# A change to a kernel

A Trainium2 kernel in raw Bass. Each change is traced through the code before it is run; then its result is given, and at the end why.

## The inputs

From the reference program:

~~~python
D_MODEL = 1024
BATCH = 1
SEQ = 256
DEPTH = 2
N_MIXERS = 2
N_POOL_GROUPS = 4
POOL_GROUP = D_MODEL // N_POOL_GROUPS
POOL_WINDOWS = (2, 4, 8, 16)
N_HEADS = 16
QK_NOPE = 64
QK_ROPE = 32
V_HEAD = 64
Q_LORA = D_MODEL // 4
KV_LORA = D_MODEL // 8
ROPE_THETA = 10000.0
D_FF = 11 * D_MODEL // 4
Q_BLOCK = 128
EPS = 1e-6
N_MOD = 9
N_POOL_LAYERS = (DEPTH + 1) // 2
N_MLA_LAYERS = DEPTH // 2
ATTN_SCALE = (QK_NOPE + QK_ROPE) ** -0.5
DEPTH_2 = 1
N_HEADS_A = 8
N_KV_HEADS_A = 2
HEAD_DIM_A = 64
IDX_HEADS = 8
IDX_DIM = 64
TOPK_MAX = 256
CONV_CH = 512
CONV_WIDTH = 31
N_MEM = 256
MEM_HEADS = 4
MEM_HEAD_DIM = 128
N_BRANCHES = 3
N_GROUPS = 4
EXPERTS_PER_GROUP = 8
N_EXPERTS = N_GROUPS * EXPERTS_PER_GROUP
TOP_K_INNER = 2
D_FF_EXPERT = 256
IN_COLS = sum(SPLIT_SIZES)
_drawn_inputs = setup_inputs
def setup_inputs(seed=0):
    out = dict(first_inputs(seed))
    for name, value in second_inputs(seed + 1).items():
        if name != "x":
            out[name + "_2"] = value
    return out
def setup_inputs(seed=0):
    import zlib
    import numpy as np
    out = dict(_drawn_inputs(seed))
    spreads = {}
    factors = {'pool_b': 2.883,
     'mla_q_norm': 4.269,
     'g_mix_2': 3.305,
     'b_gate_2': 8.0,
     'g_qa_2': 8.0,
     'g_ka_2': 8.0,
     'g_idx_k_2': 5.437,
     'conv_b_2': 8.0,
     'ln_g_2': 15.05,
     'ln_b_2': 37.712,
     'g_mem_2': 8.0,
     'g_qm_2': 8.0,
     'g_km_2': 8.0,
     'b_rg_2': 64.0,
     'b_re_2': 58.167,
     'g_ffn_2': 7.681}
    for name, (base, spread) in spreads.items():
        noise = np.random.default_rng([zlib.crc32(name.encode()), seed]).standard_normal(out[name].shape)
        drawn = base * np.exp(spread * noise) if base else spread * noise
        out[name] = __import__('jax').numpy.asarray(drawn.astype(out[name].dtype))
    for name, factor in factors.items():
        out[name] = (out[name] * factor).astype(out[name].dtype)
    return out
~~~

## The kernel

This version passes the check below. Parts that the changes do not touch are left out, as marked.

~~~python
from contextlib import ExitStack
import numpy as np
import concourse.bass as bass
from concourse import mybir
F32 = mybir.dt.float32
F32R = mybir.dt.float32r
I32 = mybir.dt.int32
AF = mybir.ActivationFunctionType
ALU = mybir.AluOpType
AX_X = mybir.AxisListType.X
P = 128
T = 2
S = 256
D = 1024
# ... lines 15 to 46 left out
    def put(self, *name):
        self.n += 1
        if name:
            self.same(*name)
        return 1
# ... lines 52 to 71 left out
        self.later, self.rate, self.after = Later(), 1.5, None
        self.holder = {}
    def wait_ge(self, sem, value):
        if value > self.top.get(sem.name, 0):
            self.e.wait_ge(sem, value)
            self.top[sem.name] = value
    def own(self):
        self.wait_ge(self.sem, self.values.n)
# ... lines 80 to 82 left out
        if bank in self.holder:
# ... lines 84 to 176 left out
def build(nc, I, out_ap):
    ctx = ExitStack()
    with ctx:
# ... lines 180 to 183 left out
        pe_done, act_done, dve_done = sem("pe_done"), sem("act_done"), sem("dve_done")
        tp, ta, tv = Values(), Values(), Values()
        PS = ctx.enter_context(nc.psum_tensor("banks", [P, 8, 512], F32))
# ... lines 187 to 195 left out
        G = [Gs[:, i, :] for i in range(3)]
# ... lines 197 to 207 left out
        st = sb("st", [P, 278])
# ... lines 209 to 221 left out
        def ypsum2(t):
            return PS[:, 2 * t:2 * t + 2, :].rearrange("p a b -> p (a b)")
# ... lines 224 to 236 left out
        xn = Arena()(T, D)
        xf = xn.rearrange("p a b -> p (a b)")
        XN_END = T * D
        dgx = [xn[:, 0, t * P:(t + 1) * P] for t in range(T)]
# ... lines 241 to 245 left out
        stk0, stk1, stk2 = G[2][0:8, 256:384], G[2][0:96, 0:128], G[2][0:48, 128:256]
# ... lines 247 to 261 left out
        mrow = xn
# ... lines 263 to 273 left out
        pT4 = [G[0][:, 0:512], G[0][:, 512:1024]]
# ... lines 275 to 293 left out
        gm = [G[1].rearrange("p (t n) -> p t n", t=T), ca]
        gc = QK.rearrange("p t a b -> p (t a b)")[:, 0:2048].rearrange("p (c t n) -> p c t n", c=2, t=T)
        yc = G[0].rearrange("p (k n) -> p k n", n=S)
        ht = G[2]
# ... lines 298 to 316 left out
        gx = xn
# ... lines 318 to 419 left out
        def tile_products(pe, u, kk, n, k, t, lhi, llo, ready, banks, s0, s1, cols=None):
# ... lines 421 to 437 left out
        def linear(pe, key, K, lhi, llo, ready, banks, first=True, last=True, mid=None, tiles=T, done=None,
                   by_tile=False, mid_k=None):
# ... lines 440 to 457 left out
        def linear_by_tile(pe, key, held, k0, K, lhi, llo, ready, banks, begin=True, mid=None, done=None,
                           mid_at=None):
# ... lines 460 to 535 left out
        def ada_end_dve(dve, a, b):
# ... lines 537 to 539 left out
            if kind == 2:
                g = G[s % 3][:, half * 512:half * 512 + 512]
                dve.wait_ge(loaded(f"G{s}"), 16)
# ... lines 543 to 629 left out
        def squares_act(act, dst, src, *name, junk=full[:, :, :].rearrange("p a b -> p (a b)")):
            act.own()
            act.e.activation(junk, src, AF.Square, accum_out=dst).then_inc(act_done, ta.put(*name))
        def diag_act(act, q, wait_x, **kw):
            for t in range(T):
                wait_x(t)
                squares_act(act, st[:, 4 + t:5 + t], x[:, t, :], "xsq", q, t, **kw)
# ... lines 637 to 705 left out
            if s:
                turn_pe(pe, s, KD, lambda t, k: x[:, t, k * P:(k + 1) * P],
                        lambda: pe.wait_ge(dve_done, tv("dg", s, 1)), bk=turn_banks(s), diag=True, last=("tf",))
        def pre_act(act, s):
            act.later.flush()
            if s:
                diag_act(act, s, lambda t: act.wait_ge(dve_done, tv("x", s - 1, t)))
                silu_table_act(act)
                v_act(act)
                scaled_act(act, s, KD, hh)
        def pre_dve(dve, s):
            dve.later.flush()
            if s:
                v_dve(dve)
                diag_dve(dve, s)
                dve.end = main_units
                split_low(dve, dve.unit_at)
                scaled_dve(dve, s, KD, hh, hl, *modulated(s), bk=turn_banks(s))
        def post_act(act, s, *name):
            act.wait_ge(loaded("sum4"), 16)
            act.e.activation(st[:, 258:259], sum4[:, 0:1], AF.Sqrt).then_inc(act_done, ta.put())
            act.wait_ge(pe_done, tp(*name))
            squares_act(act, st[:, 4:5], ypsum2(0), "sq", s, 0)
            act.wait_ge(dve_done, tv("mul", s, 1))
            squares_act(act, st[:, 5:6], ypsum2(1), "sq", s, 1)
            rstd_act(act, ("post", s), st[:, 4:6], D)
        def post_dve(dve, s, weight, *name):
            dve.wait_ge(pe_done, tp(*name))
            dve.own()
            dve.e.tensor_tensor(xn[:, 1, :], ypsum2(1), G[s % 3], ALU.mult).then_inc(dve_done, tv.put("mul", s, 1))
            dve.wait_ge(act_done, ta("sq", s, 0))
            dve.e.tensor_tensor(xn[:, 0, :], ypsum2(0), G[s % 3], ALU.mult).then_inc(dve_done, tv.put("mul", s, 0))
            dve.wait_ge(act_done, ta("sq", s, 1))
            update_dve(dve, s, weight)
        def update_dve(dve, s, weight):
            rstd_dve(dve, ("post", s), st[:, 6:8], st[:, 4:6], D, weight)
            dve.own()
            for t in range(T):
                dve.e.scalar_tensor_tensor(x[:, t, :], xn[:, t, :], st[:, 6 + t:7 + t], x[:, t, :], ALU.mult,
                                           ALU.add).then_inc(dve_done, tv.put("x", s, t))
        def modulated(q):
            return lambda k: ab[:, q, 0, k:k + 1], lambda k: ab[:, q, 1, k:k + 1]
        def edge_frees(pe, s):
            for t in range(T):
                for b in YB[t]:
                    pe.frees(b, dve_done, tv, "x", s, t)
        def y_frees(pe, *name):
            for t in range(T):
                for b in YB[t]:
                    pe.frees(b, dve_done, tv, *name)
        y_junk = AR[:, XN_END:XN_END + D]
        EDGE_BANKS = (4, 5, 6, 7)
        def edge_part(t, g):
            return full[:, g // 2, (g % 2) * 256:(g % 2) * 256 + 256].rearrange("p (k n) -> p k n", n=P)
        def edge_columns(buf, t, g):
            return buf[:, 2 * g:2 * g + 2, t * P:(t + 1) * P]
        def edge_turn_pe(pe, q, t):
            pe.wait_ge(dve_done, tv("dg", q, t))
            for g in range(4):
                b = EDGE_BANKS[g]
                pe.take(b)
                for k in (2 * g, 2 * g + 1):
                    mm = pe.e.matmul(PB[b][:, (k % 2) * P:(k % 2 + 1) * P], x[:, t, k * P:(k + 1) * P], dgx[t],
                                     start=True, stop=True)
                mm.then_inc(pe_done, tp.put("T", q, t, g))
                pe.frees(b, dve_done, tv, "tf", q, t, g)
        def edge_ready(pe, q):
            return lambda k, t: pe.wait_ge(dve_done, tv("tl", q, t, k // 2))
        def edge_pe(pe, s, q, key, banks, done):
            keep_busy(pe, EDGE_BANKS[3], 16)
            edge_turn_pe(pe, q, 0)
            linear_by_tile(pe, key, 4, 0, KD, lh, ll, edge_ready(pe, q), banks,
                           mid=lambda: edge_turn_pe(pe, q, 1), mid_at=3, done=done)
        def edge_act(act, s, q, key, silu, more=True):
            def high(t, g):
                act.wait_ge(dve_done, tv("tf", q, t, g))
                act.e.activation(edge_columns(hh, t, g), edge_part(t, g), AF.Copy).then_inc(
                    act_done, ta.put("th", q, t, g))
            def x_root(t):
                rstd_act(act, ("diag", q, t), st[:, 104 + t:105 + t], D, o=2 + t)
# ... lines 786 to 797 stand in the diff
            squares_act(act, st[:, 105:106], x[:, 1, :], junk=xn[:, 1, :])
            x_root(1)
            for t in range(T):
                for g in range(2 - 2 * t, 4):
                    high(t, g)
                if t == 0 and silu:
                    silu_table_act(act)
            held_act(act, key, 4)
            if more:
                split_high(act, act.unit_at + NUNIT - 2)
        def edge_dve(dve, s, q, key, weight, scale, bias, more=True):
            def scaled(t, g):
                b = EDGE_BANKS[g]
                dve.wait_ge(pe_done, tp("T", q, t, g))
                dve.own()
                for k in (2 * g, 2 * g + 1):
                    dve.e.tensor_scalar(edge_part(t, g)[:, k % 2, :], PB[b][:, (k % 2) * P:(k % 2 + 1) * P], scale(k),
                                        bias(k), ALU.mult, ALU.add).then_inc(dve_done, tv.put())
                tv.same("tf", q, t, g)
            def low(t, g):
                dve.wait_ge(act_done, ta("th", q, t, g))
                dve.e.tensor_tensor(edge_columns(hl, t, g), edge_part(t, g), edge_columns(hh, t, g).bitcast(F32),
                                    ALU.subtract).then_inc(dve_done, tv.put("tl", q, t, g))
            def update(t):
                dve.own()
                dve.e.scalar_tensor_tensor(x[:, t, :], xn[:, t, :], st[:, 102 + t:103 + t], x[:, t, :], ALU.mult,
                                           ALU.add).then_inc(dve_done, tv.put("x", s, t))
            def x_rstd(t):
                rstd_dve(dve, ("diag", q, t), st[:, 106 + t:107 + t], st[:, 104 + t:105 + t], D, o=2 + t)
                dve.own()
# ... lines 828 to 836 stand in the diff
            y_rstd(0)
            update(0)
            y_gain(1)
            x_rstd(0)
            y_rstd(1)
            scaled(0, 0)
            scaled(0, 1)
            low(0, 0)
            update(1)
            low(0, 1)
            scaled(0, 2)
            scaled(0, 3)
            low(0, 2)
            x_rstd(1)
            low(0, 3)
            scaled(1, 0)
            scaled(1, 1)
            low(1, 0)
            scaled(1, 2)
            low(1, 1)
            scaled(1, 3)
            low(1, 2)
            low(1, 3)
            held_dve(dve, key, 4)
            if more:
                split_low(dve, dve.unit_at + NUNIT - 2)
        def up_banks(b):
            return AB if b else (YB[0][0], YB[0][1])
        def ffn_pe(pe, q, nb, up, down, ready, between, tail=None, begun=False, edge=False):
            def spread(b):
                pe.wait_ge(dve_done, tv("ug", q, b, 1))
                pe.take(6)
                for f in range(2):
                    for t in range(T):
                        mm = pe.e.transpose(PB[6][:, f * S + t * P:f * S + (t + 1) * P],
                                            ug[b % 2][:, t, f * P:(f + 1) * P], ident[:, :])
                mm.then_inc(pe_done, tp.put("gT", q, b))
                pe.frees(6, dve_done, tv, "gl", q, b)
            def outp(b, mid=None):
                n = b % 2
                if edge and b == nb - 1:
                    linear_by_tile(pe, down(b), 2, 0, 2, lambda k, t: gT_h[n][:, k, t * P:(t + 1) * P],
                                   lambda k, t: gT_l[n][:, k, t * P:(t + 1) * P],
                                   lambda k, t: pe.wait_ge(dve_done, tv("gl", q, b)), YB, begin=False, done=("y", q))
                    return
                linear(pe, down(b), 2, lambda k, t: gT_h[n][:, k, t * P:(t + 1) * P],
                       lambda k, t: gT_l[n][:, k, t * P:(t + 1) * P],
                       lambda k, t: pe.wait_ge(dve_done, tv("gl", q, b)), YB, first=(b == 0), last=(b == nb - 1),
                       mid=mid, done=("out", q, b))
            for b in range(nb):
                hb = up_banks(b)
                if b or not begun:
                    linear(pe, up(b), KD, lh, ll, ready, [[hb[0]], [hb[1]]],
                           mid=(lambda b=b: spread(b - 1)) if b else None, done=("h", q, b))
                for t in range(T):
                    pe.frees(hb[t], dve_done, tv, "ug", q, b, t)
                if b:
                    outp(b - 1, mid=(lambda: spread(nb - 1)) if b == nb - 1 else None)
                between(b)
            if tail is not None:
                tail()
            outp(nb - 1)
        def ffn_act(act, q, nb, up, down, between, tail=None, begun=False, edge=False):
            def spread(b):
                act.wait_ge(pe_done, tp("gT", q, b))
                if b >= 2:
                    act.wait_ge(pe_done, tp("out", q, b - 2))
                act.e.activation(gT_h[b % 2][:, :, :], PB[6][:, :].rearrange("p (a b) -> p a b", b=S),
                                 AF.Copy).then_inc(act_done, ta.put("gh", q, b))
            for b in range(nb):
                if b or not begun:
                    units_act(act, up(b), KD, mid=(lambda b=b: spread(b - 1)) if b else None)
                    act.wait_ge(pe_done, tp("h", q, b))
                if b:
                    act.wait_ge(dve_done, tv("ug", q, b - 1, 1))
                for t in range(T):
                    if b == 0 and begun:
                        act.wait_ge(pe_done, tp("h", q, 0, t))
                    act.e.activation(sg[:, t, :], PB[up_banks(b)[t]][:, 0:256], AF.Silu).then_inc(
                        act_done, ta.put("silu", q, b, t))
# ... lines 917 to 1054 left out
        def start_act(act):
            act.wait_ge(pe_done, tp("cT"))
            act.e.activation(sc[:, :], PB[7][:, 0:8], AF.Silu).then_inc(act_done, ta.put("sc"))
            diag_act(act, 0, lambda t: act.wait_ge(loaded(f"x{t}"), 16), junk=x_junk)
# ... lines 1059 to 1100 left out
        def mem_norm_act(act):
            yield 0.5
            act.wait_ge(loaded("mem"), 16)
            squares_act(act, st[:, 8:9], mrow[:, 0, :], junk=mem_junk)
            yield 0.5
            squares_act(act, st[:, 9:10], mrow[:, 1, :], "memsq", junk=mem_junk)
# ... lines 1107 to 1414 left out
        MLA = Heads("mla", 16, 96, 64, lambda h, t: qrv[:, t, h, :], lambda h, t: krv[:, t, h, :], 1,
                    lambda c, h: vr[:, c, h * 64:(h + 1) * 64],
                    lambda t: xn[:, t, :].rearrange("p (h d) -> p h d", d=64), 96 ** -0.5, pr4, pT4, 1.6)
# ... lines 1418 to 1424 left out
        def xn_part(t, k):
            return xn[:, t, k * P:(k + 1) * P]
# ... lines 1427 to 1585 left out
        NORMS = {"ki": (lambda t: QK[:, t, 10:11, :], 1, 64, in_two(ht), st[:, 20:22], st[:, 22:24], 1.0),
                 "qa": (lambda t: QK[:, t, 0:10, :], 10, 64, (G[0], G[1]), st[:, 20:40], qa_rr, 0.125),
                 "qm": (lambda t: QM[:, t, :, :], 4, 128, in_two(G[0]), st[:, 108:116], qm_rr, 128 ** -0.5),
# ... lines 1589 to 2209 left out
        def route_act(act):
            act.e.activation(st[:, 258:259], sum4[:, 0:1], AF.Sqrt).then_inc(act_done, ta.put())
            for t in range(T):
                act.wait_ge(dve_done, tv("x", 6, t))
                squares_act(act, st[:, 4 + t:5 + t], x[:, t, :], "xsq", "moe", t)
# ... lines 2215 to 2566 left out
        def dense_dve(dve):
# ... lines 2568 to 2571 left out
            for t in range(T):
                dve.e.tensor_tensor(x[:, t, :], x[:, t, :], ypsum2(t), ALU.add).then_inc(
# ... lines 2574 to 2632 left out
        def gpsimd(e):
# ... lines 2634 to 2636 left out
            def gate_norm(s):
                load(f"G{s}", G[s % 3], I["norm_g"][s // 3, 2 * (s % 3) + 1:2 * (s % 3) + 2, :].to_broadcast([P, D]))
# ... lines 2639 to 2765 left out
~~~

## The check

Each version is built for the chip and then run in the instruction-level simulator with its race detector on. The run must end, and the outputs must be finite and agree with the reference within bounds. A version can fail by a data race, a semaphore race, a deadlock, NaN or inf, wrong values, a read of memory that it has not written, or a refusal by the build. The simulator fills memory that was never written with NaN and refuses most reads of bytes that still belong to an earlier tile. The race detector takes semaphore waits and drains, with what follows from them, as order. Queue order serves between TensorE's matmuls and transposes, except in the row-tile case below; on another engine it does not order a compute instruction's write after an earlier compute instruction's read, whatever the distance. It also counts as data races, when nothing orders them, two engines on one PSUM bank and 32-partition quadrant, reads included; two matmuls from different row tiles of one tiling mode into one bank and quadrant; and two Pool instructions in which different Q7 cores both read or both write the same 16 partitions, the cores being counted from each operand's start partition. A wait on an engine's compute instruction covers its earlier compute instructions. Most reads of SBUF or PSUM bytes last written under another tensor's name are refused, padding included.

## Change 1, to the kernel above

~~~diff
--- before.py
+++ after.py
@@ -786,12 +786,16 @@
             act.wait_ge(loaded("sum4"), 16)
             act.e.activation(st[:, 258:259], sum4[:, 0:1], AF.Sqrt).then_inc(act_done, ta.put())
             for t in range(T):
-                act.wait_ge(pe_done, tp("y", s, t))
+                if t == 0:
+                    act.wait_ge(pe_done, tp("y", s, t))
+                else:
+                    act.wait_ge(dve_done, tv("yg", s, t))
                 squares_act(act, st[:, 100 + t:101 + t], ypsum2(t), "sq", s, t, junk=y_junk)
                 rstd_act(act, ("post", s, t), st[:, 100 + t:101 + t], D, o=t)
-            act.wait_ge(dve_done, tv("x", s, 0))
-            squares_act(act, st[:, 104:105], x[:, 0, :], junk=xn[:, 0, :])
-            x_root(0)
+                if t == 0:
+                    act.wait_ge(dve_done, tv("x", s, 0))
+                    squares_act(act, st[:, 104:105], x[:, 0, :], junk=xn[:, 0, :])
+                    x_root(0)
             high(0, 0)
             high(0, 1)
             act.wait_ge(dve_done, tv("x", s, 1))
@@ -828,9 +832,12 @@
                 dve.e.tensor_scalar(dgx[t], ident[:, :], st[:, 106 + t:107 + t], None, ALU.mult).then_inc(
                     dve_done, tv.put("dg", q, t))
             def y_gain(t):
-                dve.wait_ge(act_done, ta("sq", s, t))
+                if t == 0:
+                    dve.wait_ge(act_done, ta("sq", s, t))
+                else:
+                    dve.wait_ge(pe_done, tp("y", s, t))
                 dve.own()
-                dve.e.tensor_tensor(xn[:, t, :], ypsum2(t), G[s % 3], ALU.mult).then_inc(dve_done, tv.put())
+                dve.e.tensor_tensor(xn[:, t, :], ypsum2(t), G[s % 3], ALU.mult).then_inc(dve_done, tv.put("yg", s, t))
             def y_rstd(t):
                 rstd_dve(dve, ("post", s, t), st[:, 102 + t:103 + t], st[:, 100 + t:101 + t], D, weight, o=t)
             y_gain(0)
~~~

### Trace

1. The hunks, in order.
   - `edge_act`, first loop: for t=1 the wait on `pe_done` at `("y", s, 1)` becomes a wait on `dve_done` at `("yg", s, 1)`. For t=0 nothing changes before `squares_act`.
   - `edge_act`, same loop: the wait on `("x", s, 0)`, the square of `x[:, 0, :]` (junk `xn[:, 0, :]`, sum `st[:, 104]`) and `x_root(0)` move ahead of the ScalarE work on `ypsum2(1)` (banks 2, 3, junk `y_junk`, sum `st[:, 101]`).
   - `edge_dve`, `y_gain`: t=1 waits on `pe_done` at `("y", s, 1)` instead of `act_done` at `("sq", s, 1)`. The increment, previously unnamed, is named `("yg", s, t)`. The count of increments stays the same.

2. ScalarE order by hand. Wait y0; square banks 0-1 ("sq" 0); root post 0; wait x0; square x0; root diag 0; wait yg1; square banks 2-3 ("sq" 1); root post 1; `high(0, 0)`; `high(0, 1)`; wait x1; square x1; `x_root(1)`; remaining `high` calls.
   VectorE order. `y_gain(0)` (waits sq0); `y_rstd(0)` (needs post 0); `update(0)` gives x0; `y_gain(1)` (waits PE y1) gives yg1; `x_rstd(0)` (needs diag 0) gives dg0; `y_rstd(1)` (needs post 1); `scaled(0, 0)`, and so on.

3. Can these two queues wait in a circle? ScalarE stops at x0, which needs only sq0 and post 0, both already issued. It then stops at yg1, which needs x0's predecessors and PE y1. VectorE at `x_rstd(0)` needs diag 0, which ScalarE issues before it waits for yg1. VectorE at `y_rstd(1)` needs post 1, which ScalarE issues after yg1, and VectorE has passed that point. `high(0, 0)` needs tf, which follows `y_rstd(1)`, so post 1 must precede `high` on ScalarE, and it does. No cycle between the two.

4. Does PE y1 depend on something VectorE or ScalarE now issues later? VectorE formerly stopped in the same `y_gain(1)` for sq1, and sq1 itself stood behind PE y1, so its dependence on y1 sits at the same program position. ScalarE now waits for x0 first. x0 needs PE y0, and `update(0)` formerly also preceded VectorE's need for y1. PE tile 1 would have to need a ScalarE instruction after post 0 for a cycle, but ScalarE formerly stopped for y1 at exactly that point. The circle does not exist.

5. The counts. The new name sits on a `tv.put` that was already there, so every later `dve_done` value is unchanged. On VectorE the waits on `act_done` run sq0, post0, diag0, post1, which matches the new issue order on ScalarE. `wait_ge` skips only values at or below its recorded top, so post1, now above diag0, is emitted. On ScalarE x0 < yg1 < tf values. On VectorE `("y", s, 1)` comes before `("T", q, 0, 0)`, since `edge_turn_pe` waits on dg0. Whether the name "yg" is used elsewhere, and how `Values` resolves names ahead of their put, lie in omitted lines. The printed code already looks up ScalarE and VectorE names across engines in both directions.

6. PSUM banks 2 and 3. Does ScalarE read them together with VectorE? The Trainium skill says any two of these engines on one bank and quadrant collide, reads included. Previously ScalarE read first and `("sq", s, 1)` held VectorE. Now VectorE reads first after PE y1, and `act.wait_ge(dve_done, tv("yg", s, t))` holds ScalarE until that instruction completes. ScalarE's square of x0, which may overlap `y_gain(1)`, touches only SBUF. Banks 0 and 1 keep the old sq0 order.

7. Is the PE write visible to ScalarE without its own wait on `pe_done`? VectorE's yg1 follows its wait on PE y1, and ScalarE waits on yg1, so the order follows through VectorE.

8. When may PE rewrite banks 2 and 3? ScalarE is now their last reader, so a release attached to the VectorE read alone would be too early. `edge_frees` uses `("x", s, t)`. For t=1 that increment is `update(1)`, after `y_rstd(1)`, which takes the root of post 1, issued after sq1 on ScalarE. The old VectorE gain had no name, so no release could have named it. The release covers both readers.
   PE may start `edge_turn_pe(pe, q, 0)` on dg0 while ScalarE still reads banks 2-3. That turn writes `EDGE_BANKS` 4 to 7, and `keep_busy` is given bank 7. The following `linear_by_tile` needs "tl", which VectorE issues after `y_rstd(1)`. No shared bank.

9. `xn[:, 1, :]`, written by `y_gain(1)`. The removed sq1 wait also covered ScalarE's earlier accesses. Which ScalarE instructions are now unordered with this write? Those after post 0: the square of x0 (junk `xn[:, 0, :]`) and the root of diag 0. Everything up to post 0 is covered by `y_rstd(0)`. The junk lies in columns of t=0, disjoint from t=1. PE's earlier reads of that row are covered by the y1 wait.

10. `xn[:, 0, :]` as junk: `update(0)` reads it and signals x0, which ScalarE awaits. Both `dgx[0]` and `dgx[1]` lie in that row. VectorE writes `dgx[0]` in `x_rstd(0)` after taking diag 0's root, which is behind the square. PE reads it after dg0. ScalarE's later squares write `y_junk` and `xn[:, 1, :]`, neither overlapping `dgx`.

11. `y_junk` starts at `XN_END`, so it is outside `xn`. Its second write now comes later, after yg1. Meanwhile VectorE can be in `x_rstd(0)`, writing `st[:, 106]` and `dgx[0]`; it then stops for post 1. Its next writes into `full` and `hl` are therefore behind the `y_junk` write. The two ScalarE writes of `y_junk` are separated by `act.own()` in `squares_act`. Loads from other queues into that part of the arena have their gates in omitted lines.

12. Statistics. The sums go to `st[:, 100]`, 104, 101, 105; the outputs are 102, 106, 103, 107. Scratch offsets are o=0, 2, 1, 3 in the new order, one per call, so swapping diag 0 and post 1 shares no slot by offset. The body of `rstd_act` is omitted. For reuse from an earlier edge, ScalarE's write of `st[:, 101]` stands behind yg1, which is later on VectorE than any earlier edge's read.

13. Values. `y_gain(1)` multiplies the raw PSUM by G, the square takes the same raw PSUM, and neither modifies it. `update(1)` still follows `y_rstd(1)`. The arithmetic and operands are the same, and no operand changes engine or memory.

14. Weighing. The riskiest new access is ScalarE's read of banks 2-3 as their last reader. It is closed in front by the yg1 wait and behind by the release on `("x", s, 1)`, reached through `y_rstd(1)`. No circular wait and no uncovered overlap was found. The remaining doubt is in omitted helpers and load gates. The forecast is a pass.

Verdict before the run: it passes the check (chance of passing: 90 in 100).

### Result

The version passed the check.

## Why change 1 passed

A near version failed with a data race:

~~~text
PsumBankConflict: PSUM bank conflict (core 0): Activation READ(banks) and the earlier DVE READ(banks) both use PSUM bank 0, partitions 0-31, and nothing orders them: the earlier instruction is DVE instruction #519 and engine Activation is only synchronized with DVE instructions through #517.
Prior Instruction I-14314 : DVE TensorTensor wait:S[pe_done]>=218 out=[dt.float32@arena_set:[[10816, 128], [1, 1024]]] in=[dt.float32@banks_set:[[4096, 128], [1, 1024]], dt.float32@Gs_set+2048:[[3072, 128], [1, 1024]]] op=AluOpType.mult  update:S[dve_done]++1
[cut]
~~~

From that version to this one:

~~~diff
--- before.py
+++ after.py
@@ -787,5 +787,8 @@
             act.e.activation(st[:, 258:259], sum4[:, 0:1], AF.Sqrt).then_inc(act_done, ta.put())
             for t in range(T):
-                act.wait_ge(pe_done, tp("y", s, t))
+                if t == 0:
+                    act.wait_ge(pe_done, tp("y", s, t))
+                else:
+                    act.wait_ge(dve_done, tv("yg", s, t))
                 squares_act(act, st[:, 100 + t:101 + t], ypsum2(t), "sq", s, t, junk=y_junk)
                 rstd_act(act, ("post", s, t), st[:, 100 + t:101 + t], D, o=t)
@@ -830,6 +833,10 @@
                     dve_done, tv.put("dg", q, t))
             def y_gain(t):
-                dve.wait_ge(pe_done, tp("y", s, t))
-                dve.e.tensor_tensor(xn[:, t, :], ypsum2(t), G[s % 3], ALU.mult).then_inc(dve_done, tv.put())
+                if t == 0:
+                    dve.wait_ge(act_done, ta("sq", s, t))
+                else:
+                    dve.wait_ge(pe_done, tp("y", s, t))
+                dve.own()
+                dve.e.tensor_tensor(xn[:, t, :], ypsum2(t), G[s % 3], ALU.mult).then_inc(dve_done, tv.put("yg", s, t))
             def y_rstd(t):
                 rstd_dve(dve, ("post", s, t), st[:, 102 + t:103 + t], st[:, 100 + t:101 + t], D, weight, o=t)
~~~

The easiest place to break is the pair of reads of each `ypsum2(t)`, one by ScalarE's square and one by VectorE's multiply. The deciding rule is stated by the check and by the Trainium skill's PSUM page: two engines on one bank and quadrant must be ordered, even when both only read.

For t=0 ScalarE reads first, and VectorE is held by `dve.wait_ge(act_done, ta("sq", s, t))`. For t=1 VectorE reads first after `pe_done`, and ScalarE is held by `act.wait_ge(dve_done, tv("yg", s, t))`.

In the near version both engines waited only on `tp("y", s, t)`. Its message shows this for t=0: the VectorE TensorTensor carries `S[pe_done]>=218` and reads `banks_set` with no offset, hence from bank 0. ScalarE was synchronized only through #517, not #519. The t=1 pair was likely unordered too, but the message does not name it.

Taking opposite orders causes no circular wait. ScalarE finishes `squares_act` on `x[:, 0, :]` and `x_root(0)` before it waits for "yg". VectorE issues `y_gain(1)` before it needs the roots of diag 0 and post 1. Where `edge_frees` is used, its release on `("x", s, 1)` follows `y_rstd(1)`, and so follows both readers.

The trace in hindsight. The forecast was right. Step 6 decided it by finding a fixed reader order for both bank pairs, and step 3 excluded the circular wait. The offsets 0, 2, 1, 3, the columns in `st` and the edge banks 4 to 7 recount correctly. Steps 5, 9, 11 and 12 rest partly on omitted bodies of `Values`, `rstd_act`, `rstd_dve` and the arena loads. Step 8 assumes that `edge_frees` is the release used, and its call is not printed. The pass settles these doubts for the simulator's check only; a chip was not run.

To carry over. When the readers of a PSUM bank on two engines are reordered, check for each tile that one reader waits on the other's completion and not only on the matmul. Then check that the two queues' waits form no circle and that the bank's release follows the new last reader.
